# Transformer trunk block: gated convolution, token mixing, feed-forward, per-layer gate

A Trainium2 kernel in Tile, and a series of changes to it. Each change is traced through the code, then its result is given.

The kernel streams 128 by 128 weight tiles through `raw`, splits each into a float32r high and low part, and adds three matmul products per tile in PSUM. Of the eight PSUM banks that the Trainium skill's page "PSUM — Partial Sum Buffer" lists, three `acc` tiles fill six and two `misc` tiles fill the others. During the `mix` and `out` phases, `deal` runs after every four weights and spends credit on queued work: `urgent` holds `norm` and `mixing`, and `todo` holds the 31 taps and the layer norm of each `conv_a`. SBUF is shared through tags, so `hd0` to `hd8` first hold mixing weights and `rows`, and later the `LATE` convolution results and feed-forward tiles. Tile derives data order from tile accesses, and slot order from the order in which the code first writes the tiles of a tag.

## The inputs

The reference program's inputs, by name, type and shape:

~~~text
x_prompt: float32 [1, 512, 2048]
x_sample: float32 [8, 8, 2048]
p_prompt: float32 [1, 1, 512, 256]
p_sample: float32 [1, 8, 8, 256]
state_conv_a: float32 [1, 8, 30, 1024]
state_ffn_conv: float32 [1, 8, 2, 11264]
g_mix: float32 [1, 2048]
w_in: float32 [1, 2048, 4096]
w_dw_a: float32 [1, 31, 1024]
b_dw_a: float32 [1, 1024]
g_ln_a: float32 [1, 1024]
b_ln_a: float32 [1, 1024]
g_ln_v: float32 [1, 1024]
b_ln_v: float32 [1, 1024]
w_s: float32 [1, 8, 128, 128]
b_s: float32 [1, 8, 128]
w_out: float32 [1, 2048, 2048]
g_ffn: float32 [1, 2048]
w_up: float32 [1, 2048, 11264]
w_dw_f: float32 [1, 3, 11264]
b_dw_f: float32 [1, 11264]
w_down: float32 [1, 5632, 2048]
g_ple: float32 [1, 2048]
w_ple_gate: float32 [1, 2048, 2048]
w_ple_proj: float32 [1, 256, 2048]
g_final: float32 [2048]
~~~

## The kernel

This version passes the check below.

~~~python
from collections import deque
from contextlib import ExitStack
import concourse.bass as bass
import concourse.tile as tile
from concourse import mybir
from concourse._compat import with_exitstack
F32 = mybir.dt.float32
F32R = mybir.dt.float32r
AF = mybir.ActivationFunctionType
ALU = mybir.AluOpType
PSUM = bass.MemoryType.PSUM
P = 128
D = 2048
KT = D // P
SEQ = 512
DB, DS = 8, 8
HT = 288
TOK = 2 * HT
NA = 8
NB = 8
TAPS = 31
HIST = TAPS - 1
DFF = 5632
NF = DFF // P
DPLE = 256
EPS = 1e-6
EXT = DB * (2 + DS) + 2 + SEQ
RATE1, RATE2 = 1.4, 1.9
LAST = [14, 15]
LATE = [4, 5, 6, 7]
CHUNKS = [6, 6, 6, 6, 5, 5, 5, 5]
VEC = {}
_n = 0
for _name, _w in (("g_mix", KT), ("w_dw_a", NA * TAPS), ("b_dw_a", NA), ("g_ln_a", NA), ("b_ln_a", NA),
                  ("g_ffn", KT), ("w_dw_f", 2 * NF * 3), ("b_dw_f", 2 * NF), ("g_ple", KT), ("g_final", KT)):
    VEC[_name] = _n
    _n += _w
NVEC = _n
UNIT = 8
SUB = 4
def plan():
    groups = []
    def add(phase, w, outs, ks):
        groups.append((phase, [(w, m) for m in outs], list(ks)))
    ks = range(KT)
    def gate(i):
        return NA + i
    def val(i):
        return i
    def vee(j):
        return 3 * NA + j
    def you(j):
        return 2 * NA + j
    add("mix", "w_in", [gate(0), val(0), gate(1)], ks)
    add("mix", "w_in", [val(1)], ks)
    for i in range(2, NA):
        add("mix", "w_in", [vee(i - 2)], ks)
        add("mix", "w_in", [you(i - 2)], ks)
        add("mix", "w_in", [gate(i)], ks)
        add("mix", "w_in", [val(i)], ks)
    add("mix", "w_in", [vee(NB - 2)], ks)
    add("mix", "w_in", [you(NB - 2)], ks)
    add("mix", "w_in", [vee(NB - 1), you(NB - 1)], ks)
    early = [k for k in range(KT) if k not in LATE]
    add("out", "w_out", [0, 1, 2], early)
    for m in range(3, KT):
        add("out", "w_out", [m], early)
    add("out2", "w_out", [0, 1, 2], LATE)
    for m in range(3, KT):
        add("out2", "w_out", [m], LATE)
    j0 = 0
    for c, n in enumerate(CHUNKS):
        js = list(range(j0, j0 + n))
        j0 += n
        ups = [x for j in js for x in (j, NF + j)]
        if c == 0:
            add("up", "w_up", ups[:3], [k for k in early if k < KT - 1] + LATE + [KT - 1])
            ups = ups[3:]
        for m in ups:
            add("up", "w_up", [m], ks)
        add("down", "w_down", [0, 1, 2], js)
        for m in range(3, KT):
            add("down", "w_down", [m], js)
    add("ple", "w_ple_gate", [0, 1, 2], ks)
    for m in range(3):
        add("ple", "w_ple_proj", [m], range(DPLE // P))
    for m in range(3, KT):
        add("ple", "w_ple_proj", [m], range(DPLE // P))
        if m not in LAST:
            add("ple", "w_ple_gate", [m], ks)
    for m in LAST:
        add("tail", "w_ple_gate", [m], ks)
    return groups
def weight_order():
    return [(w, k, m) for _, outs, ks in plan() for k in ks for w, m in outs]
@with_exitstack
def trunk_kernel(ctx: ExitStack, tc: tile.TileContext, A, O):
    nc = tc.nc
    groups = plan()
    order = weight_order()
    n_w = len(order)
    assert n_w % UNIT == 0
    pool = ctx.enter_context(tc.tile_pool(name="sb", bufs=1))
    psum = ctx.enter_context(tc.tile_pool(name="ps", bufs=1, space=PSUM))
    def tl(shape, tag, name, bufs=1, dt=F32):
        return pool.tile(shape, dt, tag=tag, name=name, bufs=bufs)
    def tmp(name, shape=(P, 2, HT)):
        return tl(list(shape), "t", name, bufs=6)
    raws, parts = {}, {}
    def load_unit(u):
        if u in raws or u * UNIT >= n_w:
            return
        t = tl([P, UNIT * P], "raw", f"raw{u}", bufs=3)
        if u == 0:
            nc.sync.dma_start(t[:, : SUB * P], A["wstream"][u][:, : SUB * P])
            nc.sync.dma_start(t[:, SUB * P :], A["wstream"][u][:, SUB * P :])
        else:
            nc.sync.dma_start(t, A["wstream"][u])
        raws[u] = t
    def split_sub(s):
        if s in parts or s * SUB >= n_w:
            return
        u = s * SUB // UNIT
        load_unit(u)
        load_unit(u + 1)
        load_unit(u + 2)
        o = (s * SUB % UNIT) * P
        raw = raws[u][:, o : o + SUB * P]
        spare = s - (n_w // SUB - 4)
        if spare < 0:
            h = tl([P, SUB * P], "wh", f"wh{s}", bufs=4, dt=F32R)
            l = tl([P, SUB * P], "wl", f"wl{s}", bufs=4, dt=F32R)
        else:
            h = tl([P, SUB * P], f"hd{4 + 2 * spare}", f"wh{s}", dt=F32R)
            l = tl([P, SUB * P], f"hd{5 + 2 * spare}", f"wl{s}", dt=F32R)
        nc.scalar.activation(h, raw, AF.Copy)
        nc.vector.tensor_tensor(out=l, in0=raw, in1=h.bitcast(F32), op=ALU.subtract)
        parts[s] = (h, l)
    def weights(i):
        s, o = i // SUB, (i % SUB) * P
        for a in range(s, s + (4 if i >= 12 else 2)):
            split_sub(a)
        h, l = parts[s]
        return h[:, o : o + P], l[:, o : o + P]
    vec = tl([P, NVEC - KT], "vec", "vec")
    vec0 = tl([P, KT], "vec0", "vec0")
    nc.scalar.dma_start(vec0, A["vecs"][:, :KT])
    def v(name, i):
        if name == "g_mix":
            return vec0[:, i : i + 1]
        c = VEC[name] + i - KT
        return vec[:, c : c + 1]
    xh, xl = {}, {}
    def split_in(k, src, scale):
        h = tl([P, 2, HT], f"xh{k}", f"xh{k}", dt=F32R)
        l = tl([P, 2, HT], f"xl{k}", f"xl{k}", dt=F32R)
        if scale is None:
            nc.scalar.activation(h, src, AF.Copy)
            nc.vector.tensor_tensor(out=l, in0=src, in1=h.bitcast(F32), op=ALU.subtract)
        else:
            nc.scalar.activation(h, src, AF.Copy, scale=scale)
            nc.vector.scalar_tensor_tensor(out=l, in0=src, scalar=scale, in1=h.bitcast(F32),
                                           op0=ALU.mult, op1=ALU.subtract)
        xh[k], xl[k] = h, l
    ss = {}
    def add_square(src, first):
        if first:
            ss["t"] = tl([P, 2, HT], "ssq", "ssq")
            nc.scalar.activation(ss["t"], src, AF.Square)
        else:
            q = tmp("sq")
            nc.scalar.activation(q, src, AF.Square)
            nc.vector.tensor_tensor(out=ss["t"], in0=ss["t"], in1=q, op=ALU.add)
    def misc(shape, name):
        return psum.tile(shape, F32, tag="misc", name=name, bufs=2)
    def rms():
        r = tl([P, 2, HT], "r", "r")
        for h in range(2):
            ps = misc([P, HT], "rps")
            nc.tensor.matmul(ps, ones_d, ss["t"][:, h, :], start=True, stop=True)
            nc.scalar.activation(r[:, h, :], ps, AF.Sqrt, bias=eps_t)
            nc.vector.reciprocal(r[:, h, :], r[:, h, :])
        return r
    warm = tl([P, 1], "early", "warm", bufs=2)
    nc.vector.memset(warm, 1.0)
    nc.scalar.activation(warm, warm, AF.Square)
    x0 = []
    for k in range(KT):
        x0.append(tl([P, 2, HT], f"res{k}", f"x0_{k}"))
        nc.sync.dma_start(x0[k], A["xT"][k])
        if k < 3:
            load_unit(k)
    nc.sync.dma_start(vec, A["vecs"][:, KT:])
    ones_d = tl([P, P], "ones_d", "ones_d")
    nc.gpsimd.memset(ones_d, 1.0 / D)
    eps_t = tl([P, 1], "eps", "eps_t")
    nc.gpsimd.memset(eps_t, EPS)
    ones_h = tl([P, P], "ones_h", "ones_h")
    nc.gpsimd.memset(ones_h, 1.0 / P)
    cen = tl([P, P], "cen", "cen")
    nc.gpsimd.memset(cen, -1.0 / P)
    nc.gpsimd.affine_select(out=cen, in_=cen, pattern=[[-1, P]], compare_op=ALU.not_equal,
                            fill=1.0 - 1.0 / P, base=0, channel_multiplier=1)
    wsT, rows = [], {}
    def load_mixing():
        for q in range(2):
            t = tl([P, 4, P], f"hd{q}", f"wsT{q}")
            nc.sync.dma_start(t, A["wsT"][:, 4 * q : 4 * q + 4, :])
            nc.gpsimd.affine_select(out=t, in_=t, pattern=[[0, 4], [1, P]], compare_op=ALU.is_ge,
                                    fill=0.0, base=0, channel_multiplier=-1)
            wsT.append(t)
        wsb = tl([DB * DS, NB, DB * DS], "hd2", "wsb")
        nc.gpsimd.memset(wsb, 0.0)
        for b in range(DB):
            nc.sync.dma_start(wsb[b * DS : (b + 1) * DS, :, b * DS : (b + 1) * DS], A["wsT"][0:DS, :, 0:DS])
        nc.gpsimd.affine_select(out=wsb, in_=wsb, pattern=[[0, NB], [1, DB * DS]], compare_op=ALU.is_ge,
                                fill=0.0, base=0, channel_multiplier=-1)
        wsT.append(wsb)
        for n, (name, tag) in enumerate((("b_s", 3), ("g_ln_v", 5), ("b_ln_v", 7))):
            rows[name] = []
            for q in range(2):
                t = tl([P, 4, P], f"hd{tag + q}", f"{name}{q}")
                nc.sync.dma_start(t, A[name][4 * q : 4 * q + 4, :].rearrange("(o h) c -> o h c", o=1)
                                    .to_broadcast([P, 4, P]))
                rows[name].append(t)
    def row(name, h):
        return rows[name][h // 4][:, h % 4, :]
    todo, urgent = deque(), deque()
    state = {"credit": 0.0, "rate": 0.0}
    def deal():
        state["credit"] += state["rate"]
        while (urgent or todo) and state["credit"] > 0:
            cost, f = (urgent or todo).popleft()
            f()
            state["credit"] -= cost
        if not (urgent or todo):
            state["credit"] = min(state["credit"], 0.0)
    def flush():
        while urgent or todo:
            (urgent or todo).popleft()[1]()
    def halves(ap):
        return ap.rearrange("p (a b) -> p a b", a=2)
    def seqs(ap):
        return ap.rearrange("p a (b c) -> p a b c", c=DS)
    res, mix = {}, {}
    held = {}
    r = {}
    def gate_done(i, z):
        g = tmp(f"ag{i}")
        nc.vector.tensor_tensor(out=g, in0=z, in1=r["t"], op=ALU.mult)
        nc.scalar.activation(g, g, AF.Sigmoid)
        nc.vector.tensor_tensor(out=g, in0=g, in1=r["t"], op=ALU.mult)
        held["gate", i] = g
    def val_done(i, acc):
        g = held.pop(("gate", i))
        ep = tl([P, HIST + SEQ], f"hd{9 + i % 3}", f"ep{i}")
        es = tl([P, DB, HIST + DS], "es", f"es{i}", bufs=3)
        nc.gpsimd.memset(ep[:, :HIST], 0.0)
        nc.gpsimd.dma_start(es[:, :, :HIST], A["histA"][i])
        nc.vector.tensor_tensor(out=halves(ep[:, HIST:]), in0=acc[:, :, :256], in1=g[:, :, :256], op=ALU.mult)
        nc.vector.tensor_tensor(out=es[:, :, HIST:].rearrange("p (a b) c -> p a b c", a=2),
                                in0=seqs(acc[:, :, 256:HT]), in1=seqs(g[:, :, 256:HT]), op=ALU.mult)
        nc.gpsimd.dma_start(O["conv_a_prompt"][i], ep[:, SEQ:])
        nc.gpsimd.dma_start(O["conv_a_sample"][i], es[:, :, DS:])
        conv_a(i, ep, es)
    def conv_a(i, ep, es):
        box = {}
        def tap(k):
            w = v("w_dw_a", i * TAPS + k)
            if k == 0:
                box["c"] = tl([P, 2, HT], "cv", f"cv{i}", bufs=2)
                cp, cs = box["c"][:, :, :256], box["c"][:, :, 256:HT]
                b = v("b_dw_a", i)
                nc.vector.tensor_scalar(out=cp, in0=halves(ep[:, :SEQ]), scalar1=w, scalar2=b,
                                        op0=ALU.mult, op1=ALU.add)
                tc.keep_in_program_order(nc.vector.tensor_scalar(
                    out=seqs(cs), in0=es[:, :, :DS].rearrange("p (a b) c -> p a b c", a=2),
                    scalar1=w, scalar2=b, op0=ALU.mult, op1=ALU.add))
                return
            cp, cs = box["c"][:, :, :256], box["c"][:, :, 256:HT]
            nc.vector.scalar_tensor_tensor(out=cp, in0=halves(ep[:, k : k + SEQ]), scalar=w, in1=cp,
                                           op0=ALU.mult, op1=ALU.add)
            tc.keep_in_program_order(nc.vector.scalar_tensor_tensor(
                out=seqs(cs), in0=es[:, :, k : k + DS].rearrange("p (a b) c -> p a b c", a=2),
                scalar=w, in1=seqs(cs), op0=ALU.mult, op1=ALU.add))
        def centre(h):
            ps = misc([P, HT], "cen")
            nc.tensor.matmul(ps, cen, box["c"][:, h, :], start=True, stop=True)
            q = tl([P, HT], "q", "qa", bufs=4)
            nc.scalar.activation(q, ps, AF.Square)
            pv = misc([P, HT], "var")
            nc.tensor.matmul(pv, ones_h, q, start=True, stop=True)
            s = tl([P, HT], "q", "qs", bufs=4)
            nc.scalar.activation(s, pv, AF.Sqrt, bias=eps_t)
            nc.vector.reciprocal(s, s)
            if h == 0:
                box["y"] = tmp(f"ya{i}")
            nc.vector.tensor_tensor(out=box["y"][:, h, :], in0=ps, in1=s, op=ALU.mult)
        def fin():
            m = tl([P, 2, HT], f"hd{LATE.index(i)}" if i in LATE else f"res{i}", f"mix{i}")
            nc.scalar.activation(m, box["y"], AF.Silu, bias=v("b_ln_a", i), scale=v("g_ln_a", i))
            mix[i] = m
        for k in range(TAPS):
            todo.append((0.74, lambda k=k: tap(k)))
        todo.append((2.3, lambda: centre(0)))
        todo.append((2.3, lambda: centre(1)))
        todo.append((0.1, fin))
    def vee_done(j, acc):
        g = tmp(f"gv{j}")
        nc.vector.tensor_tensor(out=g, in0=acc[:, :, :HT], in1=r["t"], op=ALU.mult)
        gv = tmp(f"gw{j}", (P, TOK))
        nc.scalar.activation(halves(gv[:, :SEQ]), g[:, :, :256], AF.Gelu_apprx_tanh)
        nc.scalar.activation(halves(gv[:, SEQ:]), g[:, :, 256:], AF.Gelu_apprx_tanh)
        box = {}
        def norm():
            ps = misc([P, 4, P], "vps")
            pq = misc([DB * DS, P], "vpq")
            for c in range(4):
                nc.tensor.matmul(ps[:, c, :], gv[:, c * P : (c + 1) * P], cen, start=True, stop=True)
            nc.tensor.matmul(pq, gv[:, SEQ:], cen, start=True, stop=True)
            s = tl([P, 8], "vs", f"vs{j}", bufs=2)
            junk = tl([P, HT], "q", "junk", bufs=4)
            for c in range(4):
                nc.scalar.activation(junk[:, :P], ps[:, c, :], AF.Square, accum_out=s[:, c : c + 1])
            nc.scalar.activation(junk[: DB * DS, :P], pq, AF.Square, accum_out=s[: DB * DS, 4:5])
            for a in (s[:, :4], s[: DB * DS, 4:5]):
                nc.scalar.activation(a, a, AF.Sqrt, bias=eps_t[: a.shape[0]], scale=1.0 / P)
                nc.vector.reciprocal(a, a)
            vn = tl([P, 5, P], "vn", f"vn{j}", bufs=2)
            for c in range(4):
                nc.vector.scalar_tensor_tensor(out=vn[:, c, :], in0=ps[:, c, :], scalar=s[:, c : c + 1],
                                               in1=row("g_ln_v", j), op0=ALU.mult, op1=ALU.mult)
            vs = vn[: DB * DS, 4, :]
            nc.vector.scalar_tensor_tensor(out=vs, in0=pq, scalar=s[: DB * DS, 4:5],
                                           in1=row("g_ln_v", j)[: DB * DS], op0=ALU.mult, op1=ALU.mult)
            nc.vector.tensor_tensor(out=vn[:, :4, :], in0=vn[:, :4, :],
                                    in1=row("b_ln_v", j).unsqueeze(1).to_broadcast([P, 4, P]), op=ALU.add)
            nc.vector.tensor_tensor(out=vs, in0=vs, in1=row("b_ln_v", j)[: DB * DS], op=ALU.add)
            nc.gpsimd.dma_start(O["chunk_v_prompt"][:, j * P : (j + 1) * P], vn[:, 3, :])
            nc.gpsimd.dma_start(O["chunk_v_sample"][:, j * P : (j + 1) * P], vs)
            box["vn"] = vn
        held["vee", j] = (box, norm)
        urgent.append((2.5, norm))
    def you_done(j, acc):
        g = tmp(f"gu{j}")
        nc.vector.tensor_tensor(out=g, in0=acc[:, :, :HT], in1=r["t"], op=ALU.mult)
        nc.scalar.activation(g, g, AF.Gelu_apprx_tanh)
        box, _ = held.pop(("vee", j))
        def mixing():
            vn = box["vn"]
            ps = misc([P, 4, P], "mps")
            pq = misc([P, DB * DS], "mpq")
            for c in range(4):
                nc.tensor.matmul(ps[:, c, :], vn[:, c, :], wsT[j // 4][:, j % 4, :], start=True, stop=True)
            nc.tensor.matmul(pq, vn[: DB * DS, 4, :], wsT[2][:, j, :], start=True, stop=True)
            t = tmp(f"tm{j}")
            b = row("b_s", j)
            nc.vector.tensor_tensor(out=t[:, :, :256].rearrange("p a (b c) -> p a b c", c=P),
                                    in0=ps.rearrange("p (a b) c -> p a b c", a=2),
                                    in1=b.unsqueeze(1).unsqueeze(1).to_broadcast([P, 2, 2, P]), op=ALU.add)
            nc.vector.tensor_tensor(out=seqs(t[:, :, 256:HT]), in0=pq.rearrange("p (a b c) -> p a b c", a=2, c=DS),
                                    in1=b[:, :DS].unsqueeze(1).unsqueeze(1).to_broadcast([P, 2, 4, DS]), op=ALU.add)
            m = tl([P, 2, HT], f"res{NA + j}", f"mix{NA + j}")
            nc.vector.tensor_tensor(out=m, in0=t, in1=g, op=ALU.mult)
            mix[NA + j] = m
        urgent.append((2.1, mixing))
    hid = {}
    up = {}
    chunk = {}
    def up_done(m, acc):
        j = m % NF
        s = chunk["at"][m]
        e = tl([P, EXT], "t", f"ue{m}", bufs=6)
        nc.scalar.activation(e[:, :90].rearrange("p (b c) -> p b c", c=10)[:, :, :2], chunk["hist"][:, s], AF.Copy)
        es = e[:, :80].rearrange("p (a b c) -> p a b c", a=2, c=10)
        nc.vector.tensor_tensor(out=halves(e[:, 82:]), in0=acc[:, :, :256], in1=r["t"][:, :, :256], op=ALU.mult)
        nc.vector.tensor_tensor(out=es[:, :, :, 2:], in0=seqs(acc[:, :, 256:HT]),
                                in1=seqs(r["t"][:, :, 256:HT]), op=ALU.mult)
        nc.scalar.activation(chunk["last"][:, s, :8, :], e[:, :80].rearrange("p (b c) -> p b c", c=10)[:, :, 8:], AF.Copy)
        nc.scalar.activation(chunk["last"][:, s, 8, :], e[:, EXT - 2 :], AF.Copy)
        c = tl([P, EXT - 2], "t", f"uc{m}", bufs=6)
        nc.scalar.activation(c, e[:, 2:], AF.Identity, bias=v("b_dw_f", m), scale=v("w_dw_f", 3 * m + 2))
        for k in (1, 0):
            nc.vector.scalar_tensor_tensor(out=c, in0=e[:, k : k + EXT - 2], scalar=v("w_dw_f", 3 * m + k),
                                           in1=c, op0=ALU.mult, op1=ALU.add)
        if m < NF:
            nc.scalar.activation(c, c, AF.Silu)
            up[j] = c
            return
        g = up.pop(j)
        p = tmp(f"hp{j}")
        nc.vector.tensor_tensor(out=p[:, :, :256], in0=halves(g[:, 80:]), in1=halves(c[:, 80:]), op=ALU.mult)
        cut = lambda a: a[:, :80].rearrange("p (a b c) -> p a b c", a=2, c=10)[:, :, :, :DS]
        nc.vector.tensor_tensor(out=seqs(p[:, :, 256:]), in0=cut(g), in1=cut(c), op=ALU.mult)
        slot = chunk["slot"][j]
        h = tl([P, 2, HT], f"hd{2 * slot}", f"hh{j}", dt=F32R)
        l = tl([P, 2, HT], f"hd{2 * slot + 1}", f"hl{j}", dt=F32R)
        nc.scalar.activation(h, p, AF.Copy)
        nc.vector.tensor_tensor(out=l, in0=p, in1=h.bitcast(F32), op=ALU.subtract)
        hid[j] = (h, l)
    def begin_chunk(c):
        j0 = sum(CHUNKS[:c])
        n = CHUNKS[c]
        ms = [x for j in range(j0, j0 + n) for x in (j, NF + j)]
        chunk["at"] = {m: s for s, m in enumerate(ms)}
        chunk["slot"] = {j: j - j0 for j in range(j0, j0 + n)}
        hist = tl([P, 2 * n, DB + 1, 2], "hist", f"hist{c}", bufs=2)
        last = tl([P, 2 * n, DB + 1, 2], "last", f"last{c}", bufs=2)
        nc.gpsimd.memset(hist[:, :, DB, :], 0.0)
        tc.keep_in_program_order(nc.sync.dma_start(hist[:, :, :DB, :], A["histF"][:, 2 * j0 : 2 * (j0 + n)]))
        chunk["hist"], chunk["last"], chunk["j0"], chunk["n"] = hist, last, j0, n
    def end_chunk():
        j0, n = chunk["j0"], chunk["n"]
        nc.gpsimd.dma_start(O["ffn_conv"][:, 2 * j0 : 2 * (j0 + n)], chunk["last"])
    pending = []
    def splits(scale, done):
        while pending and pending[0] in res and pending[0] not in done:
            k = pending.pop(0)
            split_in(k, res[k], scale and v(scale, k))
    i_w = 0
    prev = None
    n_chunk = -1
    left = {}
    for _, outs, ks in groups:
        for o in outs:
            left[o] = left.get(o, 0) + 1
    ple = {}
    state["rate"] = RATE1
    last_of = {}
    for gi, (phase, outs, ks) in enumerate(groups):
        last_of[phase] = gi
    for gi, (phase, outs, ks) in enumerate(groups):
        w0 = outs[0][0]
        final = gi == last_of[phase]
        if phase == "out" and prev == "mix":
            while urgent or not all(k in mix for k in ks):
                (urgent or todo).popleft()[1]()
            state["rate"] = RATE2
            for k in ks:
                if k not in split_now:
                    split_in(k, mix[k], None)
        if phase == "out2" and prev == "out":
            while todo:
                todo.popleft()[1]()
            state["rate"] = 0.0
            for k in ks:
                split_in(k, mix[k], None)
            r.clear()
        if phase == "up" and prev == "out2":
            for k in LATE:
                split_in(k, res[k], v("g_ffn", k))
            r["t"] = rms()
        if phase == "up" and prev != "up":
            n_chunk += 1
            begin_chunk(n_chunk)
        if phase == "down" and prev == "up":
            end_chunk()
        if phase == "ple" and prev == "down":
            r["t"] = rms()
            for k in range(DPLE // P):
                pt = tmp(f"p{k}")
                nc.sync.dma_start(pt, A["pT"][k])
                h = tl([P, 2, HT], f"hd{2 * k}", f"ph{k}", dt=F32R)
                l = tl([P, 2, HT], f"hd{2 * k + 1}", f"pl{k}", dt=F32R)
                nc.scalar.activation(h, pt, AF.Copy)
                nc.vector.tensor_tensor(out=l, in0=pt, in1=h.bitcast(F32), op=ALU.subtract)
                ple[k] = (h, l)
        prev = phase
        if phase == "tail":
            break
        accs = [psum.tile([P, 2, 512], F32, tag="acc", name=f"acc{gi}_{n}", bufs=3) for n in range(len(outs))]
        xr = {}
        if phase == "out":
            for _, m in outs:
                xr[m] = tmp(f"xr{m}")
                nc.sync.dma_start(xr[m], A["xT"][m])
        split_now = set()
        if gi == 0:
            split_sub(0)
            split_in(0, x0[0], v("g_mix", 0))
            split_in(1, x0[1], v("g_mix", 1))
        for ki, k in enumerate(ks):
            if gi == 0 and k == 10:
                load_mixing()
            if w0 == "w_down":
                bh, bl = hid[k]
            elif w0 == "w_ple_proj":
                bh, bl = ple[k]
            else:
                bh, bl = xh[k], xl[k]
            for n, (w, m) in enumerate(outs):
                assert order[i_w] == (w, k, m)
                wh, wl = weights(i_w)
                i_w += 1
                st, sp = ki == 0, ki == len(ks) - 1
                for h in range(2):
                    nc.tensor.matmul(accs[n][:, h, :HT], wh, bh[:, h, :], start=st, stop=False)
                for h in range(2):
                    nc.tensor.matmul(accs[n][:, h, :HT], wh, bl[:, h, :], start=False, stop=False)
                for h in range(2):
                    nc.tensor.matmul(accs[n][:, h, :HT], wl, bh[:, h, :], start=False, stop=sp)
                if i_w % SUB == 0:
                    deal()
            if gi == 0:
                if k + 2 < KT:
                    split_in(k + 2, x0[k + 2], v("g_mix", k + 2))
                if k >= 2:
                    add_square(x0[k - 2], k == 2)
            if final and phase == "mix" and k in mix and k not in LATE:
                split_in(k, mix[k], None)
                split_now.add(k)
        first_gate = None
        if gi == 0:
            add_square(x0[KT - 2], False)
            add_square(x0[KT - 1], False)
            first_gate = tmp("ag_raw")
            nc.scalar.activation(first_gate, accs[0][:, :, :HT], AF.Copy)
            r["t"] = rms()
        for n, (w, m) in enumerate(outs):
            acc = accs[n]
            if w == "w_in":
                if m < NA:
                    val_done(m, acc)
                elif m < 2 * NA:
                    gate_done(m - NA, acc[:, :, :HT] if first_gate is None or n else first_gate)
                elif m < 3 * NA:
                    you_done(m - 2 * NA, acc)
                else:
                    vee_done(m - 3 * NA, acc)
            elif w == "w_out":
                if phase == "out":
                    res[m] = tl([P, 2, HT], f"res{m}", f"x1_{m}")
                    nc.vector.tensor_tensor(out=res[m], in0=acc[:, :, :HT], in1=xr[m], op=ALU.add)
                else:
                    nc.vector.tensor_tensor(out=res[m], in0=acc[:, :, :HT], in1=res[m], op=ALU.add)
                    if m not in LATE:
                        split_in(m, res[m], v("g_ffn", m))
                    add_square(res[m], m == 0)
            elif w == "w_up":
                up_done(m, acc)
            elif w == "w_down":
                nc.vector.tensor_tensor(out=res[m], in0=acc[:, :, :HT], in1=res[m], op=ALU.add)
                if n_chunk == len(CHUNKS) - 1:
                    split_in(m, res[m], v("g_ple", m))
                    add_square(res[m], m == 0)
            elif w == "w_ple_gate" and m not in held:
                g = tmp(f"pg{m}")
                nc.vector.tensor_tensor(out=g, in0=acc[:, :, :HT], in1=r["t"], op=ALU.mult)
                nc.scalar.activation(g, g, AF.Sigmoid)
                if ("proj", m) in held:
                    a = held.pop(("proj", m))
                    finish_ple = True
                    nc.vector.tensor_tensor(out=g, in0=a[:, :, :HT], in1=g, op=ALU.mult)
                else:
                    held["pgate", m] = g
                    finish_ple = False
            else:
                if ("pgate", m) in held:
                    g = held.pop(("pgate", m))
                    nc.vector.tensor_tensor(out=g, in0=acc[:, :, :HT], in1=g, op=ALU.mult)
                    finish_ple = True
                else:
                    held["proj", m] = acc
                    finish_ple = False
                    if m in LAST:
                        a = tmp(f"pp{m}")
                        nc.scalar.activation(a, acc[:, :, :HT], AF.Copy)
                        held["proj", m] = a
            if phase == "ple" and finish_ple:
                nc.vector.tensor_tensor(out=res[m], in0=res[m], in1=g, op=ALU.add)
                add_square(res[m], m == 0)
    accs = {m: psum.tile([P, 2, 512], F32, tag="acc", name=f"acc_{m}", bufs=3) for m in LAST}
    gates = {m: tmp(f"pg{m}") for m in LAST}
    squares = {m: tmp(f"sq{m}") for m in LAST}
    def gate_half(m, h, then=None):
        acc = accs[m]
        for k in range(KT):
            i = i_w + LAST.index(m) * KT + k
            assert order[i] == ("w_ple_gate", k, m)
            wh, wl = weights(i)
            nc.tensor.matmul(acc[:, h, :HT], wh, xh[k][:, h, :], start=k == 0, stop=False)
            nc.tensor.matmul(acc[:, h, :HT], wh, xl[k][:, h, :], start=False, stop=False)
            nc.tensor.matmul(acc[:, h, :HT], wl, xh[k][:, h, :], start=False, stop=k == KT - 1)
            if k == 10 and then is not None:
                then()
        with tc.high_priority(offset=400):
            gate_rest(m, h, acc)
    def gate_rest(m, h, acc):
        g = gates[m][:, h, :]
        nc.vector.tensor_tensor(out=g, in0=acc[:, h, :HT], in1=r["t"][:, h, :], op=ALU.mult)
        sig[m, h] = nc.scalar.activation(g, g, AF.Sigmoid).ins
        p = held["proj", m][:, h, :]
        nc.vector.tensor_tensor(out=p, in0=g, in1=p, op=ALU.mult)
        x = res[m][:, h, :]
        nc.vector.tensor_tensor(out=x, in0=x, in1=p, op=ALU.add)
        nc.scalar.activation(squares[m][:, h, :], x, AF.Square)
        if m == LAST[-1]:
            early = tl([P, 1], "early", f"early{h}", bufs=2)
            nc.scalar.activation(early, squares[m][:, h, :1], AF.Sqrt)
    def finish_half(h):
        ps = misc([P, HT], "rps")
        nc.tensor.matmul(ps, ones_d, ss["t"][:, h, :], start=True, stop=False)
        for m in LAST:
            nc.tensor.matmul(ps, ones_d, squares[m][:, h, :], start=False, stop=m == LAST[-1])
        f = tl([P, HT], "q", f"rf{h}", bufs=4)
        nc.scalar.activation(f, ps, AF.Sqrt, bias=eps_t)
        nc.vector.reciprocal(f, f)
        for q in range(KT // 2):
            if h == 0:
                y = tl([P, 2, HT], "cv" if q % 2 else "vn", f"y{h}_{q}", bufs=2)
                for k in range(2):
                    x = res[2 * q + k][:, h, :]
                    nc.vector.tensor_tensor(out=y[:, k, :], in0=x, in1=f, op=ALU.mult)
            else:
                y = scaled[q]
                nc.vector.tensor_tensor(out=y, in0=y, in1=f.unsqueeze(1).to_broadcast([P, 2, HT]), op=ALU.mult)
            nc.sync.dma_start(O["yT"][2 * q : 2 * q + 2, :, h, :].rearrange("k p t -> p k t"), y)
    scaled, sig = {}, {}
    def scale_half(h, ks):
        for k in ks:
            x = res[k][:, h, :]
            if h == 0:
                o = x
            else:
                if k % 2 == 0:
                    tag, bufs = (f"hd{k // 2}", 1) if k < 8 else ("raw", 3) if k < 14 else ("cv", 2)
                    scaled[k // 2] = tl([P, 2, HT], tag, f"y1_{k // 2}", bufs=bufs)
                o = scaled[k // 2][:, k % 2, :]
            nc.scalar.activation(o, x, AF.Copy, scale=v("g_final", k))
    rest = range(KT - len(LAST))
    gate_half(LAST[0], 0)
    with tc.issue_after(sig[LAST[0], 0]):
        scale_half(0, rest)
    gate_half(LAST[1], 0)
    scale_half(0, LAST)
    gate_half(LAST[0], 1, lambda: finish_half(0))
    with tc.issue_after(sig[LAST[1], 0]):
        scale_half(1, rest)
    gate_half(LAST[1], 1)
    scale_half(1, LAST)
    finish_half(1)
_OUTS = [("yT", (KT, P, 2, HT)), ("conv_a_prompt", (NA, P, HIST)), ("conv_a_sample", (NA, P, DB, HIST)),
         ("ffn_conv", (P, 2 * NF, DB + 1, 2)), ("chunk_v_prompt", (P, NB * P)), ("chunk_v_sample", (DB * DS, NB * P))]
def _tokens(prompt, sample):
    import numpy as np
    c = prompt.shape[-1]
    a = np.concatenate([prompt.reshape(2, 256, c), sample.reshape(2, 32, c)], axis=1)
    return np.ascontiguousarray(a.transpose(2, 0, 1)).reshape(c // P, P, 2, HT)
def kernel(**inputs):
    import numpy as np
    import concourse.bacc as _bacc
    import concourse.tile as _tile
    from concourse.bass_utils import run_bass_kernel_spmd as _run
    I = {k: np.asarray(a) for k, a in inputs.items()}
    W = {k: I[k][0] for k in ("w_in", "w_out", "w_up", "w_down", "w_ple_gate", "w_ple_proj")}
    stream = np.stack([W[w][k * P : (k + 1) * P, m * P : (m + 1) * P] for w, k, m in weight_order()])
    n = stream.shape[0]
    stream = np.ascontiguousarray(stream.reshape(n // UNIT, UNIT, P, P).transpose(0, 2, 1, 3))
    def chan(a):
        a = a.reshape(a.shape[:-1] + (-1, P))
        a = np.moveaxis(a, (-1, -2), (0, 1))
        return a.reshape(P, -1)
    vecs = np.concatenate([chan(I[k][0]) if k != "g_final" else chan(I[k]) for k in VEC], axis=1)
    arrays = {
        "wstream": stream.reshape(n // UNIT, P, UNIT * P),
        "vecs": np.ascontiguousarray(vecs),
        "xT": _tokens(I["x_prompt"][0], I["x_sample"]),
        "pT": _tokens(I["p_prompt"][0, 0], I["p_sample"][0]),
        "wsT": np.ascontiguousarray(I["w_s"][0].transpose(2, 0, 1)),
        "b_s": np.ascontiguousarray(I["b_s"][0]),
        "g_ln_v": np.ascontiguousarray(I["g_ln_v"][0].reshape(NB, P)),
        "b_ln_v": np.ascontiguousarray(I["b_ln_v"][0].reshape(NB, P)),
        "histA": np.ascontiguousarray(I["state_conv_a"][0].transpose(2, 0, 1)).reshape(NA, P, DB, HIST),
    }
    hf = I["state_ffn_conv"][0].transpose(2, 0, 1).reshape(2, NF, P, DB, 2)
    arrays["histF"] = np.ascontiguousarray(hf.transpose(2, 1, 0, 3, 4)).reshape(P, 2 * NF, DB, 2)
    nc = _bacc.Bacc("TRN2", target_bir_lowering=False, num_devices=1)
    A = {k: nc.dram_tensor(f"in_{k}", a.shape, F32, kind="ExternalInput").ap() for k, a in arrays.items()}
    O = {k: nc.dram_tensor(f"out_{k}", s, F32, kind="ExternalOutput").ap() for k, s in _OUTS}
    with _tile.TileContext(nc) as tc:
        trunk_kernel(tc, A, O)
    g = _run(nc, [{f"in_{k}": a for k, a in arrays.items()}], core_ids=[0]).results[0]
    g = {k: np.asarray(g[f"out_{k}"]) for k, _ in _OUTS}
    y = g["yT"].reshape(D, 2, HT).transpose(1, 2, 0)
    y_prompt = np.ascontiguousarray(y[:, :256]).reshape(1, SEQ, D)
    y_sample = np.ascontiguousarray(y[:, 256:]).reshape(DB, DS, D)
    cap = np.ascontiguousarray(g["conv_a_prompt"].reshape(NA * P, HIST).T)[None, None]
    cas = np.ascontiguousarray(g["conv_a_sample"].reshape(NA * P, DB, HIST).transpose(1, 2, 0))[None]
    f = g["ffn_conv"].reshape(P, NF, 2, DB + 1, 2).transpose(3, 4, 2, 1, 0).reshape(DB + 1, 2, 2 * DFF)
    ffp = np.ascontiguousarray(f[DB:])[None]
    ffs = np.ascontiguousarray(f[:DB])[None]
    cvp = np.ascontiguousarray(g["chunk_v_prompt"])[None, None]
    cvs = np.ascontiguousarray(g["chunk_v_sample"]).reshape(1, DB, DS, NB * P)
    return y_prompt, y_sample, cap, cas, ffp, ffs, cvp, cvs
~~~

## The check

Each version is built for the chip and then run in the instruction-level simulator with its race detector on. The run must end, and the outputs must be finite and agree with the reference within bounds. A version can fail by a data race (a PSUM bank conflict among them), a semaphore race, a deadlock, NaN or inf, wrong values, a read of memory that it has not written, or a refusal by the build. The simulator fills memory that was never written with NaN and refuses most reads of bytes that still belong to an earlier tile. Tile gives a tile its slot at its first write; tiles of one tag take their slots in the order in which the code first writes them, while other ready work may be reordered; a deadlock over slots is found when the kernel is built.

## Change 1, to the kernel above

~~~diff
--- before.py
+++ after.py
@@ -271,8 +271,8 @@
                 box["c"] = tl([P, 2, HT], "cv", f"cv{i}", bufs=2)
                 cp, cs = box["c"][:, :, :256], box["c"][:, :, 256:HT]
                 b = v("b_dw_a", i)
-                nc.vector.tensor_scalar(out=cp, in0=halves(ep[:, :SEQ]), scalar1=w, scalar2=b,
-                                        op0=ALU.mult, op1=ALU.add)
+                tc.keep_in_program_order(nc.vector.tensor_scalar(
+                    out=cp, in0=halves(ep[:, :SEQ]), scalar1=w, scalar2=b, op0=ALU.mult, op1=ALU.add))
                 tc.keep_in_program_order(nc.vector.tensor_scalar(
                     out=seqs(cs), in0=es[:, :, :DS].rearrange("p (a b) c -> p a b c", a=2),
                     scalar1=w, scalar2=b, op0=ALU.mult, op1=ALU.add))
~~~

The change wraps the prompt half of tap 0 in `conv_a` in `tc.keep_in_program_order`, as the sample half already is. Two things are to be checked: whether the pinned first write of each `cv{i}` can get a slot of tag `cv` without waiting on work that must follow it, and whether its read of `ep` still follows the memset and multiply that fill it.

`cv{i}` is first written by tap 0 and last read by the `cen` matmuls of `centre`. Tag `cv` has two slots, so `cv{i}` takes the slot of `cv{i-2}`. `todo` is first in, first out, so all 34 entries of conv i-2 precede tap 0 of conv i.

Read at its strictest, the pin would also keep tap 0 behind all VectorE work emitted earlier. The multiply into `ep{i+3}` would matter there, because that tile needs the `hd` slot which the 31 taps of `ep{i}` release. After the first group, 100 `deal` calls precede `val_done(7)`: 140 credits, less six `norm` and six `mixing` costs (27.6), leave 112.4. Tap 0 of conv 4 is reached after 4 × 27.64 = 110.56, so it precedes `val_done(7)`. For conv 3 the pair is 82.92 against 94.6. Every wait of tap 0 points to earlier code.

`val_done(i)` emits the memset of `ep[:, :HIST]` and the multiply into `ep[:, HIST:]` before `conv_a` queues any tap. The read of `ep[:, :SEQ]` depends on both writes through the tile, and a pin removes no dependency.

Verdict: it passes the check.

Result: the version passed the check.

## Change 2, to the kernel above

~~~diff
--- before.py
+++ after.py
@@ -25,7 +25,7 @@
 DPLE = 256
 EPS = 1e-6
 EXT = DB * (2 + DS) + 2 + SEQ
-RATE1, RATE2 = 1.4, 1.9
+RATE1, RATE2 = 1.8, 2.0
 LAST = [14, 15]
 LATE = [4, 5, 6, 7]
 CHUNKS = [6, 6, 6, 6, 5, 5, 5, 5]
~~~

The change raises `RATE1` to 1.8 and `RATE2` to 2.0, so `deal` emits queued work earlier among the matmuls. Two things are to be checked: whether each `LATE` `mix{i}` tile can get its slot in `hd0` to `hd3` when `mixing` calls that read the earlier tiles come later in the code, and whether the six slots of tag `t` suffice for the new interleaving.

`fin` puts `mix4` to `mix7` in `hd0` to `hd3`, after `wsT0`, `wsT1`, `wsb` and `b_s0`. `wsT0` and `b_s0` end with `mixing(3)`, while `mixing(7)` reads `wsT1` and `wsb`. After the first group `mix` has 116 deals: 208.8 credits, less seven `norm` and seven `mixing` costs (32.2), leave 176.6. Conv 5 ends at 165.84 and conv 6 at 193.48, so only `mix5` is emitted ahead of a reader of its slot's holder. Its Silu is not pinned, and `mixing(7)` reads `vn`, `wsT`, `b_s` and `gu7`, none made from `mix5`. `mixing(7)` therefore runs first and frees `hd1`.

Until then `ya5` keeps one of the six slots of `t`. Conv 6 reaches `centre` at 188.78, so the tiles after `ya5` are `gu6`, `tm6`, `gv7`, `gw7`, `gu7` and `tm7`. `mixing(6)` frees the first two, and the last four fit in the five other slots. In `out`, three `xr` tiles and `ya6` make four.

Verdict: it passes the check.

Result: the version passed the check.

## Change 3, on top of change 2

~~~diff
--- before.py
+++ after.py
@@ -25,7 +25,7 @@
 DPLE = 256
 EPS = 1e-6
 EXT = DB * (2 + DS) + 2 + SEQ
-RATE1, RATE2 = 1.8, 2.0
+RATE1, RATE2 = 2.0, 2.2
 LAST = [14, 15]
 LATE = [4, 5, 6, 7]
 CHUNKS = [6, 6, 6, 6, 5, 5, 5, 5]
@@ -197,10 +197,14 @@
     nc.gpsimd.memset(eps_t, EPS)
     ones_h = tl([P, P], "ones_h", "ones_h")
     nc.gpsimd.memset(ones_h, 1.0 / P)
+    ones_r = tl([P, P], "ones_r", "ones_r", dt=F32R)
+    nc.scalar.activation(ones_r, ones_h, AF.Copy)
     cen = tl([P, P], "cen", "cen")
     nc.gpsimd.memset(cen, -1.0 / P)
     nc.gpsimd.affine_select(out=cen, in_=cen, pattern=[[-1, P]], compare_op=ALU.not_equal,
                             fill=1.0 - 1.0 / P, base=0, channel_multiplier=1)
+    cen_r = tl([P, P], "cen_r", "cen_r", dt=F32R)
+    nc.scalar.activation(cen_r, cen, AF.Copy)
     wsT, rows = [], {}
     def load_mixing():
         for q in range(2):
@@ -283,27 +287,46 @@
             tc.keep_in_program_order(nc.vector.scalar_tensor_tensor(
                 out=seqs(cs), in0=es[:, :, k : k + DS].rearrange("p (a b) c -> p a b c", a=2),
                 scalar=w, in1=seqs(cs), op0=ALU.mult, op1=ALU.add))
-        def centre(h):
-            ps = misc([P, HT], "cen")
-            nc.tensor.matmul(ps, cen, box["c"][:, h, :], start=True, stop=True)
-            q = tl([P, HT], "q", "qa", bufs=4)
-            nc.scalar.activation(q, ps, AF.Square)
-            pv = misc([P, HT], "var")
-            nc.tensor.matmul(pv, ones_h, q, start=True, stop=True)
-            s = tl([P, HT], "q", "qs", bufs=4)
-            nc.scalar.activation(s, pv, AF.Sqrt, bias=eps_t)
-            nc.vector.reciprocal(s, s)
-            if h == 0:
-                box["y"] = tmp(f"ya{i}")
-            nc.vector.tensor_tensor(out=box["y"][:, h, :], in0=ps, in1=s, op=ALU.mult)
+        def scratch(n, name, dt=F32):
+            return tl([P, 2, HT], f"hd{5 + n}" if i in LATE else f"res{LATE[n]}", f"{name}{i}", dt=dt)
+        def parts_of(src):
+            h, l = scratch(0, "lnh", F32R), scratch(1, "lnl", F32R)
+            nc.scalar.activation(h, src, AF.Copy)
+            nc.vector.tensor_tensor(out=l, in0=src, in1=h.bitcast(F32), op=ALU.subtract)
+            box["parts"] = (h, l)
+        def summed(w, h, name):
+            ps = misc([P, HT], name)
+            for n in range(2):
+                nc.tensor.matmul(ps, w, box["parts"][n][:, h, :], start=n == 0, stop=n == 1)
+            return ps
+        def centre():
+            box["cc"] = scratch(2, "lnc")
+            for h in range(2):
+                nc.scalar.activation(box["cc"][:, h, :], summed(cen_r, h, "cen"), AF.Copy)
+        def square():
+            box["q"] = scratch(3, "lnq")
+            nc.scalar.activation(box["q"], box["cc"], AF.Square)
+            parts_of(box["q"])
+        def spread():
+            box["s"] = scratch(3, "lns")
+            for h in range(2):
+                nc.scalar.activation(box["s"][:, h, :], summed(ones_r, h, "var"), AF.Sqrt, bias=eps_t)
+        def norm(h):
+            x, f = box["cc"][:, h, :], box["s"][:, h, :]
+            nc.vector.reciprocal(f, f)
+            nc.vector.tensor_tensor(out=x, in0=x, in1=f, op=ALU.mult)
         def fin():
             m = tl([P, 2, HT], f"hd{LATE.index(i)}" if i in LATE else f"res{i}", f"mix{i}")
-            nc.scalar.activation(m, box["y"], AF.Silu, bias=v("b_ln_a", i), scale=v("g_ln_a", i))
+            nc.scalar.activation(m, box["cc"], AF.Silu, bias=v("b_ln_a", i), scale=v("g_ln_a", i))
             mix[i] = m
         for k in range(TAPS):
             todo.append((0.74, lambda k=k: tap(k)))
-        todo.append((2.3, lambda: centre(0)))
-        todo.append((2.3, lambda: centre(1)))
+        todo.append((1.5, lambda: parts_of(box["c"])))
+        todo.append((1.0, centre))
+        todo.append((1.5, square))
+        todo.append((1.0, spread))
+        todo.append((2.2, lambda: norm(0)))
+        todo.append((2.2, lambda: norm(1)))
         todo.append((0.1, fin))
     def vee_done(j, acc):
         g = tmp(f"gv{j}")
@@ -319,7 +342,7 @@
                 nc.tensor.matmul(ps[:, c, :], gv[:, c * P : (c + 1) * P], cen, start=True, stop=True)
             nc.tensor.matmul(pq, gv[:, SEQ:], cen, start=True, stop=True)
             s = tl([P, 8], "vs", f"vs{j}", bufs=2)
-            junk = tl([P, HT], "q", "junk", bufs=4)
+            junk = tl([P, HT], "q", "junk", bufs=2)
             for c in range(4):
                 nc.scalar.activation(junk[:, :P], ps[:, c, :], AF.Square, accum_out=s[:, c : c + 1])
             nc.scalar.activation(junk[: DB * DS, :P], pq, AF.Square, accum_out=s[: DB * DS, 4:5])
@@ -581,7 +604,7 @@
             nc.tensor.matmul(acc[:, h, :HT], wh, xh[k][:, h, :], start=k == 0, stop=False)
             nc.tensor.matmul(acc[:, h, :HT], wh, xl[k][:, h, :], start=False, stop=False)
             nc.tensor.matmul(acc[:, h, :HT], wl, xh[k][:, h, :], start=False, stop=k == KT - 1)
-            if k == 10 and then is not None:
+            if k == 9 and then is not None:
                 then()
         with tc.high_priority(offset=400):
             gate_rest(m, h, acc)
@@ -602,9 +625,12 @@
         nc.tensor.matmul(ps, ones_d, ss["t"][:, h, :], start=True, stop=False)
         for m in LAST:
             nc.tensor.matmul(ps, ones_d, squares[m][:, h, :], start=False, stop=m == LAST[-1])
-        f = tl([P, HT], "q", f"rf{h}", bufs=4)
-        nc.scalar.activation(f, ps, AF.Sqrt, bias=eps_t)
-        nc.vector.reciprocal(f, f)
+        f = tl([P, HT], "q", f"rf{h}", bufs=2)
+        with tc.high_priority(offset=400):
+            root = nc.scalar.activation(f, ps, AF.Sqrt, bias=eps_t).ins
+            nc.vector.reciprocal(f, f)
+        with tc.issue_after(root):
+            scale_half(1, rest if h == 0 else LAST)
         for q in range(KT // 2):
             if h == 0:
                 y = tl([P, 2, HT], "cv" if q % 2 else "vn", f"y{h}_{q}", bufs=2)
@@ -634,10 +660,7 @@
     gate_half(LAST[1], 0)
     scale_half(0, LAST)
     gate_half(LAST[0], 1, lambda: finish_half(0))
-    with tc.issue_after(sig[LAST[1], 0]):
-        scale_half(1, rest)
     gate_half(LAST[1], 1)
-    scale_half(1, LAST)
     finish_half(1)
 _OUTS = [("yT", (KT, P, 2, HT)), ("conv_a_prompt", (NA, P, HIST)), ("conv_a_sample", (NA, P, DB, HIST)),
          ("ffn_conv", (P, 2 * NF, DB + 1, 2)), ("chunk_v_prompt", (P, NB * P)), ("chunk_v_sample", (DB * DS, NB * P))]
~~~

The change raises both rates, rewrites the layer norm of `conv_a` with split float32r matmuls, and moves `scale_half(1, ...)` into `finish_half`. Two things are to be checked: whether `LATE` scratch in `hd5` to `hd8` can get its slots without a cycle through `cv`, the pinned taps and `vee_done`'s `norm`, and whether each `scaled` tile is written before `finish_half(1)` reads it.

`parts_of` puts `lnl4` in `hd6`, after `g_ln_v1`, which `norm` reads for j = 4 to 7. A conv costs 32.44, so conv 4 has emitted `spread` after 129.76 + 22.94 + 5.0 = 157.7. After the first group, 104 deals precede `vee_done(6)`: 208 credits, less six `norm` and six `mixing` costs (27.6), leave 180.4. So `centre` and `spread` of conv 4 stand before `norm` 6 and 7.

Tag `misc` has two slots, first written in code order. `centre` fills both with `cen` tiles: the n = 0 matmul reads `lnh4`, and the n = 1 matmul needs `lnl4`. Two `var` tiles follow, then the two tiles of `mixing` 5, then the `vps` of `norm` 6. The circle is: `lnl4` waits for `hd6`, `hd6` for `norm` 6 and 7, those for `misc`, and `misc` for `lnl4`. `cv4`, read by the same subtract, stays held too.

`finish_half(0)` writes `scaled[0]` to `scaled[6]`, and `finish_half(1)` writes `scaled[7]` before its loop. That place holds, but the slots deadlock.

Verdict: it deadlocks.

Result: the version deadlocked.

~~~text
DeadlockException: Deadlock detected!
Tile hist2_12049 (needed by I-12051, InstMemset from kernel.py::432) is waiting for a slot of tag 'hist' of pool 'sb' (bufs=2); all of that tag's slots are held by hist0_7439, hist1_9744.
Tile xh8_4957 (needed by I-4959, InstActivation from kernel.py::158) is waiting for a slot of tag 'xh8' (without tag= or offset=, a tile's tag is its name) of pool 'sb' (bufs=1); all of that tag's slots are held by xh8_338.
Tile xh0_4787 (needed by I-4789, InstActivation from kernel.py::158) is waiting for a slot of tag 'xh0' (without tag= or offset=, a tile's tag is its name) of pool 'sb' (bufs=1); all of that tag's slots are held by xh0_129.
[cut]
~~~

## Change 4, on top of change 1

~~~diff
--- before.py
+++ after.py
@@ -25,7 +25,7 @@
 DPLE = 256
 EPS = 1e-6
 EXT = DB * (2 + DS) + 2 + SEQ
-RATE1, RATE2 = 1.4, 1.9
+RATE1, RATE2 = 1.7, 2.0
 LAST = [14, 15]
 LATE = [4, 5, 6, 7]
 CHUNKS = [6, 6, 6, 6, 5, 5, 5, 5]
@@ -197,10 +197,14 @@
     nc.gpsimd.memset(eps_t, EPS)
     ones_h = tl([P, P], "ones_h", "ones_h")
     nc.gpsimd.memset(ones_h, 1.0 / P)
+    ones_r = tl([P, P], "ones_r", "ones_r", dt=F32R)
+    nc.scalar.activation(ones_r, ones_h, AF.Copy)
     cen = tl([P, P], "cen", "cen")
     nc.gpsimd.memset(cen, -1.0 / P)
     nc.gpsimd.affine_select(out=cen, in_=cen, pattern=[[-1, P]], compare_op=ALU.not_equal,
                             fill=1.0 - 1.0 / P, base=0, channel_multiplier=1)
+    cen_r = tl([P, P], "cen_r", "cen_r", dt=F32R)
+    nc.scalar.activation(cen_r, cen, AF.Copy)
     wsT, rows = [], {}
     def load_mixing():
         for q in range(2):
@@ -278,32 +282,50 @@
                     scalar1=w, scalar2=b, op0=ALU.mult, op1=ALU.add))
                 return
             cp, cs = box["c"][:, :, :256], box["c"][:, :, 256:HT]
-            nc.vector.scalar_tensor_tensor(out=cp, in0=halves(ep[:, k : k + SEQ]), scalar=w, in1=cp,
-                                           op0=ALU.mult, op1=ALU.add)
+            tc.keep_in_program_order(nc.vector.scalar_tensor_tensor(
+                out=cp, in0=halves(ep[:, k : k + SEQ]), scalar=w, in1=cp, op0=ALU.mult, op1=ALU.add))
             tc.keep_in_program_order(nc.vector.scalar_tensor_tensor(
                 out=seqs(cs), in0=es[:, :, k : k + DS].rearrange("p (a b) c -> p a b c", a=2),
                 scalar=w, in1=seqs(cs), op0=ALU.mult, op1=ALU.add))
-        def centre(h):
-            ps = misc([P, HT], "cen")
-            nc.tensor.matmul(ps, cen, box["c"][:, h, :], start=True, stop=True)
-            q = tl([P, HT], "q", "qa", bufs=4)
-            nc.scalar.activation(q, ps, AF.Square)
-            pv = misc([P, HT], "var")
-            nc.tensor.matmul(pv, ones_h, q, start=True, stop=True)
-            s = tl([P, HT], "q", "qs", bufs=4)
-            nc.scalar.activation(s, pv, AF.Sqrt, bias=eps_t)
-            nc.vector.reciprocal(s, s)
-            if h == 0:
-                box["y"] = tmp(f"ya{i}")
-            nc.vector.tensor_tensor(out=box["y"][:, h, :], in0=ps, in1=s, op=ALU.mult)
+        def scratch(n, name, dt=F32):
+            return tl([P, 2, HT], f"hd{5 + n}" if i in LATE else f"res{LATE[n]}", f"{name}{i}", dt=dt)
+        def parts_of(src):
+            h, l = scratch(0, "lnh", F32R), scratch(1, "lnl", F32R)
+            nc.scalar.activation(h, src, AF.Copy)
+            nc.vector.tensor_tensor(out=l, in0=src, in1=h.bitcast(F32), op=ALU.subtract)
+            box["parts"] = (h, l)
+        def summed(w, h, name):
+            ps = misc([P, HT], name)
+            for n in range(2):
+                nc.tensor.matmul(ps, w, box["parts"][n][:, h, :], start=n == 0, stop=n == 1)
+            return ps
+        def centre():
+            box["cc"] = scratch(2, "lnc")
+            for h in range(2):
+                nc.scalar.activation(box["cc"][:, h, :], summed(cen_r, h, "cen"), AF.Copy)
+        def square():
+            nc.scalar.activation(box["c"], box["cc"], AF.Square)
+            parts_of(box["c"])
+        def spread():
+            box["s"] = box["c"]
+            for h in range(2):
+                nc.scalar.activation(box["s"][:, h, :], summed(ones_r, h, "var"), AF.Sqrt, bias=eps_t)
+        def norm(h):
+            x, f = box["cc"][:, h, :], box["s"][:, h, :]
+            nc.vector.reciprocal(f, f)
+            nc.vector.tensor_tensor(out=x, in0=x, in1=f, op=ALU.mult)
         def fin():
             m = tl([P, 2, HT], f"hd{LATE.index(i)}" if i in LATE else f"res{i}", f"mix{i}")
-            nc.scalar.activation(m, box["y"], AF.Silu, bias=v("b_ln_a", i), scale=v("g_ln_a", i))
+            nc.scalar.activation(m, box["cc"], AF.Silu, bias=v("b_ln_a", i), scale=v("g_ln_a", i))
             mix[i] = m
         for k in range(TAPS):
             todo.append((0.74, lambda k=k: tap(k)))
-        todo.append((2.3, lambda: centre(0)))
-        todo.append((2.3, lambda: centre(1)))
+        todo.append((1.5, lambda: parts_of(box["c"])))
+        todo.append((1.0, centre))
+        todo.append((1.5, square))
+        todo.append((1.0, spread))
+        todo.append((2.2, lambda: norm(0)))
+        todo.append((2.2, lambda: norm(1)))
         todo.append((0.1, fin))
     def vee_done(j, acc):
         g = tmp(f"gv{j}")
@@ -319,7 +341,7 @@
                 nc.tensor.matmul(ps[:, c, :], gv[:, c * P : (c + 1) * P], cen, start=True, stop=True)
             nc.tensor.matmul(pq, gv[:, SEQ:], cen, start=True, stop=True)
             s = tl([P, 8], "vs", f"vs{j}", bufs=2)
-            junk = tl([P, HT], "q", "junk", bufs=4)
+            junk = tl([P, HT], "q", "junk", bufs=2)
             for c in range(4):
                 nc.scalar.activation(junk[:, :P], ps[:, c, :], AF.Square, accum_out=s[:, c : c + 1])
             nc.scalar.activation(junk[: DB * DS, :P], pq, AF.Square, accum_out=s[: DB * DS, 4:5])
@@ -581,7 +603,7 @@
             nc.tensor.matmul(acc[:, h, :HT], wh, xh[k][:, h, :], start=k == 0, stop=False)
             nc.tensor.matmul(acc[:, h, :HT], wh, xl[k][:, h, :], start=False, stop=False)
             nc.tensor.matmul(acc[:, h, :HT], wl, xh[k][:, h, :], start=False, stop=k == KT - 1)
-            if k == 10 and then is not None:
+            if k == 9 and then is not None:
                 then()
         with tc.high_priority(offset=400):
             gate_rest(m, h, acc)
@@ -602,9 +624,12 @@
         nc.tensor.matmul(ps, ones_d, ss["t"][:, h, :], start=True, stop=False)
         for m in LAST:
             nc.tensor.matmul(ps, ones_d, squares[m][:, h, :], start=False, stop=m == LAST[-1])
-        f = tl([P, HT], "q", f"rf{h}", bufs=4)
-        nc.scalar.activation(f, ps, AF.Sqrt, bias=eps_t)
-        nc.vector.reciprocal(f, f)
+        f = tl([P, HT], "q", f"rf{h}", bufs=2)
+        with tc.high_priority(offset=400):
+            root = nc.scalar.activation(f, ps, AF.Sqrt, bias=eps_t).ins
+            nc.vector.reciprocal(f, f)
+        with tc.issue_after(root):
+            scale_half(1, rest if h == 0 else LAST)
         for q in range(KT // 2):
             if h == 0:
                 y = tl([P, 2, HT], "cv" if q % 2 else "vn", f"y{h}_{q}", bufs=2)
@@ -634,10 +659,7 @@
     gate_half(LAST[1], 0)
     scale_half(0, LAST)
     gate_half(LAST[0], 1, lambda: finish_half(0))
-    with tc.issue_after(sig[LAST[1], 0]):
-        scale_half(1, rest)
     gate_half(LAST[1], 1)
-    scale_half(1, LAST)
     finish_half(1)
 _OUTS = [("yT", (KT, P, 2, HT)), ("conv_a_prompt", (NA, P, HIST)), ("conv_a_sample", (NA, P, DB, HIST)),
          ("ffn_conv", (P, 2 * NF, DB + 1, 2)), ("chunk_v_prompt", (P, NB * P)), ("chunk_v_sample", (DB * DS, NB * P))]
~~~

The change pins every tap, raises the rates, rewrites the `conv_a` layer norm with split float32r matmuls reusing `box["c"]`, and moves `scale_half(1, ...)` into `finish_half`. Two things are to be checked: whether every read of `box["c"]` precedes its overwrite by `square` and `spread`, and whether pinned taps can get `cv` slots while `LATE` scratch waits for rows in `hd5` to `hd7`.

The taps and the first `parts_of(box["c"])` read the convolution result. `square` overwrites it from `box["cc"]`, which comes from matmuls over both parts, so those reads are over. `spread` writes the roots from `var` tiles whose matmuls read the parts of the squares. Each overwrite follows the reads.

Conv 5 starts at 162.2 and takes the `cv` slot of conv 3, while conv 6 starts at 194.64. After the first group `mix` has 116 deals: 197.2 credits, less seven `norm` and seven `mixing` costs (32.2), leave 165.0. So the taps emitted in `mix` need no slot of `cv4`, but `spread` of conv 4, done at 157.7, precedes `norm` 7.

`lnh4` gets `hd5`, free after `norm` 3. `lnl4` needs `hd6`, held by `g_ln_v1` until `norm` 7 reads it. The `vps` of `norm` 7 comes after two `cen` and two `var` tiles in `misc`. The `cen` tiles cannot free either slot before their n = 1 matmuls read `lnl4`. So `lnl4` waits for `norm` 7, `norm` 7 for `misc`, and `misc` for `lnl4`.

Verdict: it deadlocks.

Result: the version deadlocked.

~~~text
DeadlockException: Deadlock detected!
Tile hist2_12033 (needed by I-12035, InstMemset from kernel.py::431) is waiting for a slot of tag 'hist' of pool 'sb' (bufs=2); all of that tag's slots are held by hist0_7423, hist1_9728.
Tile lnl4_4658 (needed by I-4660, InstTensorTensor from kernel.py::295) is waiting for a slot of tag 'hd6' of pool 'sb' (bufs=1); all of that tag's slots are held by g_ln_v1_453.
Tile wh140_5373 (needed by I-5375, InstActivation from kernel.py::136) is waiting for a slot of tag 'wh' of pool 'sb' (bufs=4); all of that tag's slots are held by wh136_5226, wh137_5258, wh138_5294, wh139_5328.
Tile acc30_0_5368 (needed by I-5377, InstMatmult from kernel.py::519) is waiting for a slot of tag 'acc' of pool 'ps' (bufs=3); all of that tag's slots are held by acc29_0_5043, acc29_1_5044, acc29_2_5045.
[cut]
~~~

## Change 5, on top of change 1

~~~diff
--- before.py
+++ after.py
@@ -25,7 +25,7 @@
 DPLE = 256
 EPS = 1e-6
 EXT = DB * (2 + DS) + 2 + SEQ
-RATE1, RATE2 = 1.4, 1.9
+RATE1, RATE2 = 1.7, 2.0
 LAST = [14, 15]
 LATE = [4, 5, 6, 7]
 CHUNKS = [6, 6, 6, 6, 5, 5, 5, 5]
@@ -197,10 +197,14 @@
     nc.gpsimd.memset(eps_t, EPS)
     ones_h = tl([P, P], "ones_h", "ones_h")
     nc.gpsimd.memset(ones_h, 1.0 / P)
+    ones_r = tl([P, P], "ones_r", "ones_r", dt=F32R)
+    nc.scalar.activation(ones_r, ones_h, AF.Copy)
     cen = tl([P, P], "cen", "cen")
     nc.gpsimd.memset(cen, -1.0 / P)
     nc.gpsimd.affine_select(out=cen, in_=cen, pattern=[[-1, P]], compare_op=ALU.not_equal,
                             fill=1.0 - 1.0 / P, base=0, channel_multiplier=1)
+    cen_r = tl([P, P], "cen_r", "cen_r", dt=F32R)
+    nc.scalar.activation(cen_r, cen, AF.Copy)
     wsT, rows = [], {}
     def load_mixing():
         for q in range(2):
@@ -278,32 +282,51 @@
                     scalar1=w, scalar2=b, op0=ALU.mult, op1=ALU.add))
                 return
             cp, cs = box["c"][:, :, :256], box["c"][:, :, 256:HT]
-            nc.vector.scalar_tensor_tensor(out=cp, in0=halves(ep[:, k : k + SEQ]), scalar=w, in1=cp,
-                                           op0=ALU.mult, op1=ALU.add)
+            tc.keep_in_program_order(nc.vector.scalar_tensor_tensor(
+                out=cp, in0=halves(ep[:, k : k + SEQ]), scalar=w, in1=cp, op0=ALU.mult, op1=ALU.add))
             tc.keep_in_program_order(nc.vector.scalar_tensor_tensor(
                 out=seqs(cs), in0=es[:, :, k : k + DS].rearrange("p (a b) c -> p a b c", a=2),
                 scalar=w, in1=seqs(cs), op0=ALU.mult, op1=ALU.add))
-        def centre(h):
-            ps = misc([P, HT], "cen")
-            nc.tensor.matmul(ps, cen, box["c"][:, h, :], start=True, stop=True)
-            q = tl([P, HT], "q", "qa", bufs=4)
-            nc.scalar.activation(q, ps, AF.Square)
-            pv = misc([P, HT], "var")
-            nc.tensor.matmul(pv, ones_h, q, start=True, stop=True)
-            s = tl([P, HT], "q", "qs", bufs=4)
-            nc.scalar.activation(s, pv, AF.Sqrt, bias=eps_t)
-            nc.vector.reciprocal(s, s)
-            if h == 0:
-                box["y"] = tmp(f"ya{i}")
-            nc.vector.tensor_tensor(out=box["y"][:, h, :], in0=ps, in1=s, op=ALU.mult)
+        def scratch(n, name, dt=F32):
+            return tl([P, 2, HT], f"hd{5 + n}" if i in LATE else f"res{LATE[n]}", f"{name}{i}", dt=dt)
+        def parts_of(src):
+            h, l = scratch(0, "lnh", F32R), scratch(1, "lnl", F32R)
+            nc.scalar.activation(h, src, AF.Copy)
+            nc.vector.tensor_tensor(out=l, in0=src, in1=h.bitcast(F32), op=ALU.subtract)
+            box["parts"] = (h, l)
+        def summed(w, h, name):
+            ps = misc([P, HT], name)
+            for n in range(2):
+                nc.tensor.matmul(ps, w, box["parts"][n][:, h, :], start=n == 0, stop=n == 1)
+            return ps
+        def centre():
+            box["cc"] = scratch(2, "lnc")
+            for h in range(2):
+                nc.scalar.activation(box["cc"][:, h, :], summed(cen_r, h, "cen"), AF.Copy)
+        def square():
+            box["q"] = scratch(3, "lnq")
+            nc.scalar.activation(box["q"], box["cc"], AF.Square)
+            parts_of(box["q"])
+        def spread():
+            box["s"] = scratch(3, "lns")
+            for h in range(2):
+                nc.scalar.activation(box["s"][:, h, :], summed(ones_r, h, "var"), AF.Sqrt, bias=eps_t)
+        def norm(h):
+            x, f = box["cc"][:, h, :], box["s"][:, h, :]
+            nc.vector.reciprocal(f, f)
+            nc.vector.tensor_tensor(out=x, in0=x, in1=f, op=ALU.mult)
         def fin():
             m = tl([P, 2, HT], f"hd{LATE.index(i)}" if i in LATE else f"res{i}", f"mix{i}")
-            nc.scalar.activation(m, box["y"], AF.Silu, bias=v("b_ln_a", i), scale=v("g_ln_a", i))
+            nc.scalar.activation(m, box["cc"], AF.Silu, bias=v("b_ln_a", i), scale=v("g_ln_a", i))
             mix[i] = m
         for k in range(TAPS):
             todo.append((0.74, lambda k=k: tap(k)))
-        todo.append((2.3, lambda: centre(0)))
-        todo.append((2.3, lambda: centre(1)))
+        todo.append((1.5, lambda: parts_of(box["c"])))
+        todo.append((1.0, centre))
+        todo.append((1.5, square))
+        todo.append((1.0, spread))
+        todo.append((2.2, lambda: norm(0)))
+        todo.append((2.2, lambda: norm(1)))
         todo.append((0.1, fin))
     def vee_done(j, acc):
         g = tmp(f"gv{j}")
@@ -319,7 +342,7 @@
                 nc.tensor.matmul(ps[:, c, :], gv[:, c * P : (c + 1) * P], cen, start=True, stop=True)
             nc.tensor.matmul(pq, gv[:, SEQ:], cen, start=True, stop=True)
             s = tl([P, 8], "vs", f"vs{j}", bufs=2)
-            junk = tl([P, HT], "q", "junk", bufs=4)
+            junk = tl([P, HT], "q", "junk", bufs=2)
             for c in range(4):
                 nc.scalar.activation(junk[:, :P], ps[:, c, :], AF.Square, accum_out=s[:, c : c + 1])
             nc.scalar.activation(junk[: DB * DS, :P], pq, AF.Square, accum_out=s[: DB * DS, 4:5])
@@ -581,7 +604,7 @@
             nc.tensor.matmul(acc[:, h, :HT], wh, xh[k][:, h, :], start=k == 0, stop=False)
             nc.tensor.matmul(acc[:, h, :HT], wh, xl[k][:, h, :], start=False, stop=False)
             nc.tensor.matmul(acc[:, h, :HT], wl, xh[k][:, h, :], start=False, stop=k == KT - 1)
-            if k == 10 and then is not None:
+            if k == 9 and then is not None:
                 then()
         with tc.high_priority(offset=400):
             gate_rest(m, h, acc)
@@ -602,9 +625,12 @@
         nc.tensor.matmul(ps, ones_d, ss["t"][:, h, :], start=True, stop=False)
         for m in LAST:
             nc.tensor.matmul(ps, ones_d, squares[m][:, h, :], start=False, stop=m == LAST[-1])
-        f = tl([P, HT], "q", f"rf{h}", bufs=4)
-        nc.scalar.activation(f, ps, AF.Sqrt, bias=eps_t)
-        nc.vector.reciprocal(f, f)
+        f = tl([P, HT], "q", f"rf{h}", bufs=2)
+        with tc.high_priority(offset=400):
+            root = nc.scalar.activation(f, ps, AF.Sqrt, bias=eps_t).ins
+            nc.vector.reciprocal(f, f)
+        with tc.issue_after(root):
+            scale_half(1, rest if h == 0 else LAST)
         for q in range(KT // 2):
             if h == 0:
                 y = tl([P, 2, HT], "cv" if q % 2 else "vn", f"y{h}_{q}", bufs=2)
@@ -634,10 +660,7 @@
     gate_half(LAST[1], 0)
     scale_half(0, LAST)
     gate_half(LAST[0], 1, lambda: finish_half(0))
-    with tc.issue_after(sig[LAST[1], 0]):
-        scale_half(1, rest)
     gate_half(LAST[1], 1)
-    scale_half(1, LAST)
     finish_half(1)
 _OUTS = [("yT", (KT, P, 2, HT)), ("conv_a_prompt", (NA, P, HIST)), ("conv_a_sample", (NA, P, DB, HIST)),
          ("ffn_conv", (P, 2 * NF, DB + 1, 2)), ("chunk_v_prompt", (P, NB * P)), ("chunk_v_sample", (DB * DS, NB * P))]
~~~

The change pins every tap, raises the rates, rewrites the `conv_a` layer norm with split float32r matmuls and separate scratch, and moves `scale_half(1, ...)` into `finish_half`. Two things are to be checked: whether `lnq` and `lns` can share one slot in turn, and whether pinned taps can get `cv` slots while `LATE` scratch in `hd5` to `hd8` waits for the last readers of `rows`.

`lnq` and `lns` share `res7`, or `hd8` for `LATE`, with one slot. The last reader of `lnq` is the subtract in the second `parts_of`. `lns` is written from `var` tiles whose matmuls read both parts of `lnq`, so the two take turns.

`hd5` and `hd7` hold rows that end with `norm` 3, but `hd6` and `hd8` hold `g_ln_v1` and `b_ln_v1`, read up to `norm` 7. The 116 deals of `mix` after its first group give 197.2 credits, less 32.2 for seven `norm` and seven `mixing`: 165.0. Conv 4 finishes `spread` at 157.7, before `norm` 7 is emitted. Conv 5 starts at 162.2 in the slot of `cv3`, so its pinned taps do not wait for `cv4`.

`misc` has two slots, written in code order. Conv 4's `cen` tiles take both through `lnh4` and need `lnl4` to finish, and the `vps` of `norm` 7 comes behind them and two `var` tiles. `lnl4` waits for `norm` 7 to release `hd6`, closing the circle. `lnq` would wait on `hd8` likewise, but it needs `box["cc"]`, so `lnl4` stops first.

Verdict: it deadlocks.

Result: the version deadlocked.

~~~text
DeadlockException: Deadlock detected!
Tile hist2_12049 (needed by I-12051, InstMemset from kernel.py::432) is waiting for a slot of tag 'hist' of pool 'sb' (bufs=2); all of that tag's slots are held by hist0_7439, hist1_9744.
Tile lnl4_4666 (needed by I-4668, InstTensorTensor from kernel.py::295) is waiting for a slot of tag 'hd6' of pool 'sb' (bufs=1); all of that tag's slots are held by g_ln_v1_453.
Tile wh140_5383 (needed by I-5385, InstActivation from kernel.py::136) is waiting for a slot of tag 'wh' of pool 'sb' (bufs=4); all of that tag's slots are held by wh136_5236, wh137_5268, wh138_5304, wh139_5338.
Tile acc30_0_5378 (needed by I-5387, InstMatmult from kernel.py::520) is waiting for a slot of tag 'acc' of pool 'ps' (bufs=3); all of that tag's slots are held by acc29_0_5053, acc29_1_5054, acc29_2_5055.
[cut]
~~~
